# A change to a kernel

A Trainium2 kernel in raw Bass. Each change is traced through the code before it is run; then its result is given, and at the end why.

## The inputs

From the reference program:

~~~python
D_MODEL = 1024
BATCH = 1
SEQ = 512
DEPTH = 2
DEC_BATCH = 8
DEC_SEQ = 1
PAST_LEN = 4096
PAGE_SIZE = 128
N_A_LAYERS = DEPTH // 2
N_B_LAYERS = DEPTH - N_A_LAYERS
N_DENSE = (DEPTH + 1) // 2
N_MOE = DEPTH // 2
DN_HEADS = 6
DN_DK = 128
DN_DV = 128
DN_QK_DIM = DN_HEADS * DN_DK
DN_V_DIM = DN_HEADS * DN_DV
CONV_W = 4
CONV_DIM = 2 * DN_QK_DIM + DN_V_DIM
CHUNK = 64
MLA_HEADS = 6
Q_LORA = 384
KV_LORA = 256
QK_NOPE = 128
QK_ROPE = 64
V_HEAD = 128
ROPE_THETA = 10000.0
Q_BLOCK = 128
MLA_SCALE = (QK_NOPE + QK_ROPE) ** -0.5
N_MEM = 256
MEM_HEADS = 4
MEM_HD = 64
MEM_DIM = MEM_HEADS * MEM_HD
MIX_WIDTH = DN_V_DIM + MEM_DIM
IN_A = CONV_DIM + DN_V_DIM + 2 * DN_HEADS + MEM_DIM
IN_B = Q_LORA + MEM_DIM
D_FF = 2816
N_EXPERTS = 8
TOP_K = 2
D_FF_E = 1408
EPS = 1e-6
kernel_name = "yoco_gdn_mla_memory_decoder_step"
F32 = jnp.float32
~~~

The reference program's inputs, by name, type and shape:

~~~text
x_prompt: float32 [1, 512, 1024]
x_sample: float32 [8, 1, 1024]
cache_mem_k: float32 [2, 8, 256, 4, 64]
cache_mem_v: float32 [2, 8, 256, 4, 64]
cache_ckv: float32 [320, 128, 256]
cache_kpe: float32 [320, 128, 64]
state_delta: float32 [1, 8, 6, 128, 128]
state_conv: float32 [1, 8, 3, 2304]
page_table: int32 [8, 32]
mem_prompt: float32 [1, 256, 1024]
g_mix: float32 [2, 1024]
g_ffn: float32 [2, 1024]
g_final: float32 [1024]
w_in_a: float32 [1, 1024, 3340]
conv_w: float32 [1, 4, 2304]
a_log: float32 [1, 6]
dt_bias: float32 [1, 6]
g_onorm: float32 [1, 128]
w_in_b: float32 [1, 1024, 640]
g_qlora: float32 [1, 384]
w_q_b: float32 [1, 384, 1152]
g_kv: float32 [1024]
w_kv_a: float32 [1024, 320]
g_ckv: float32 [256]
w_uk: float32 [256, 6, 128]
w_uv: float32 [256, 6, 128]
g_mem: float32 [2, 1024]
w_mem_kv: float32 [2, 1024, 512]
w_out: float32 [2, 1024, 1024]
w_gate: float32 [1, 1024, 2816]
w_up: float32 [1, 1024, 2816]
w_down: float32 [1, 2816, 1024]
w_router: float32 [1, 1024, 8]
we_gate: float32 [1, 8, 1024, 1408]
we_up: float32 [1, 8, 1024, 1408]
we_down: float32 [1, 8, 1408, 1024]
~~~

## The kernel

This version passes the check below. Parts that the changes do not touch are left out, as marked.

~~~python
from contextlib import ExitStack
import concourse.bass as bass
from concourse import mybir
F32 = mybir.dt.float32
F32R = mybir.dt.float32r
U8 = mybir.dt.uint8
I32 = mybir.dt.int32
ALU = mybir.AluOpType
ACT = mybir.ActivationFunctionType
X = mybir.AxisListType.X
P = 128
D = 1024
KT = D // P
S = 512
NB = 8
T = S + NB
HALF = T // 2
HALVES = [(0, HALF), (HALF, T)]
NT = S // P
H = 6
HD = 128
CW = 4
QKV = 3 * H
CONV = QKV * HD
IN_A = CONV + H * HD + 2 * H + 256
MEM = 256
MH = 4
MD = 64
QL = 384
KV = 256
ROPE = 64
QH = HD + ROPE
QHP = KV + ROPE
FE = 1408
FB = FE // P
DENSE_PARTS = 2
NE = 8
PAGES = 32
GP = 8
NG = PAGES // GP
PAIRS = NB * PAGES // 2
SP_PAIRS = PAGES // 2
PSLOTS = 8
AHEAD = 2
LAG = 6
WS = 11
DS = 4
DENSE_WS = 8
GU_HIGH, D_HIGH = WS - DENSE_WS, 2
DENSE_USES = [len(range(s, 2 * FB, DENSE_WS)) for s in range(WS)]
DENSE_USES[DENSE_WS:] = [0] * GU_HIGH
BLOCKS = 2 * FB + KT
SPLIT_AHEAD = 2
EXPERT_USES = [6, 5, 6, 5, 4, 4, 6, 6]
EPS = 1e-6
MLA_SCALE = QH ** -0.5
MEM_SCALE = MD ** -0.5
UW = 3 + S + NB * CW
CONVW = UW - 3
LEVELS = 7
SEL = 2 * H
NORM_MIX0, NORM_FFN0, NORM_KV, NORM_MIX1, NORM_FFN1, NORM_FINAL = range(6)
GAIN = {NORM_MIX0: 0, NORM_MIX1: 1, NORM_FFN0: 2, NORM_FFN1: 3, NORM_FINAL: 4, NORM_KV: 5}
GAIN_MEM = 6
SLOTS = 176
ROWS = SLOTS // 2
PASSES = (2 * T + NE * (SLOTS - 1)) // SLOTS
ZROWS = -(-(PASSES + 1) * SLOTS // P)
ZFILL = 4
ZCOLS = 256
NGAIN = 8
NEG = -1e30
def build(nc, a, o):
    (y_prompt, y_sample, p_delta, p_conv, p_ckv, p_kpe, p_mem_k, p_mem_v, s_delta, s_conv, s_ckv, s_kpe) = o
    with ExitStack() as ctx:
        def sb(name, shape, dt=F32):
            return ctx.enter_context(nc.sbuf_tensor(name, shape, dt))[:]
        base = {}
        def fixed(name, shape, dt=F32):
            t = sb(name, shape, dt)
            base[name] = nc.sbuf_base - t.free_size() * 4
            return t
        def rounded(name, shape, over, at=0):
            return nc.alloc_sbuf_tensor_at(name, [P] + list(shape), F32R, offset=base[over] + at)[:]
        def sem(name):
            return ctx.enter_context(nc.semaphore(name))
        slots = nc.dram_tensor("slots", (ZROWS * P, D), F32).ap()
# ... lines 88 to 92 left out
        CF = sb("CF", [P, 5 * P + NE + PASSES + 1])
        order = CF[:, 5 * P:5 * P + NE]
        numbers = CF[:, 5 * P + NE:-1]
        run = CF[:, 5 * P + NE + PASSES:]
        ident, ones, incl, cmask, rotT = (CF[:, i * P:(i + 1) * P] for i in range(5))
        sel = sb("sel", [SEL, SEL, P])
        gains = sb("gains", [P, KT, NGAIN])
        convw = sb("convw", [P, QKV, 28])
        cnew = sb("cnew", [P, QKV, 11])
        g_on = sb("g_on", [P, 1])
        g_ql = sb("g_ql", [P, 3])
# ... lines 104 to 107 left out
        dtb = sb("dtb", [P, H])
        epst = sb("epst", [P, 2])
        wba = sb("wba", [P, KT, 2 * H])
        wrt = sb("wrt", [P, KT, NE])
# ... lines 112 to 118 left out
        def bit(*shape):
            n = 1
            for k in shape:
                n *= k
            v = small[:, taken[0]:taken[0] + n]
            taken[0] += n
            if len(shape) == 2:
                v = v.rearrange("p (a b) -> p a b", a=shape[0])
            if len(shape) == 3:
                v = v.rearrange("p (a b c) -> p a b c", a=shape[0], b=shape[1])
            return v
# ... lines 130 to 157 left out
        BGT = rstd[0:2 * H, :]
        arena_bytes = 102960
        arena = fixed("arena", [P, arena_bytes // 4])
        def place(at, *shape):
            n = 1
            for s in shape:
                n *= s
            assert at % 4 == 0 and at + 4 * n <= arena_bytes, (at, shape)
            v = arena[:, at // 4:at // 4 + n]
            if len(shape) == 2:
                v = v.rearrange("p (a b) -> p a b", a=shape[0])
            if len(shape) == 3:
                v = v.rearrange("p (a b c) -> p a b c", a=shape[0], b=shape[1])
            return v, at + 4 * n
        xtok, q = place(0, 5, D)
        gtok, q = place(q, D)
        cvtok, q = place(q, CONV)
        mtok, q = place(q, 2, D)
        mnT, q = place(q, 2, KT, MEM)
        mscr, q = place(q, D)
        kvT, q = place(q, 2, 4, MEM)
        mkt, q = place(q, 2, 2, MEM)
        qkv, q = place(0, QKV, T)
        zs, q = place(q, H, T)
        mq0, q = place(q, 2, T)
        gdn0 = q
        U, q = place(q, 2, UW + 1)
        Y, q = place(q, 2, CONVW)
        Einv, q = place(gdn0, 3, S)
        nWT, q = place(q, 3, S)
        QKT, q = place(q, 3, S)
        LT, q = place(q, 3, S)
        Dinv, q = place(q, 3, S)
        Xs, q = place(q, 3, S)
        cout, _ = place(q, 2, 512)
        EG, q = place(q, S)
        DT, q = place(q, S)
        t1, _ = place(q, S)
        kbg, q = place(q, S)
        vn, q = place(q, 3, P)
        St, q = place(q, 3, P)
        lmw, q = place(q, 2 * LEVELS * P // 4)
        lmask = lmw.bitcast(U8).rearrange("p (l j) -> p l j", l=2 * LEVELS)
        sqb, q = place(gdn0, 2, T)
        nrb, q = place(q, 2, T)
        Ssb, q = place(q, 2, NB * P)
        ktok, q = place(q, H * P)
        kmask, q = place(q, NB, P)
        D_RING = arena_bytes // 32 * 32 - DS * FB * P * 4
        d_ring, q = place(D_RING, DS, FB * P)
        def placed(name, q, *shape):
            _, end = place(q, *shape)
            return rounded(name, shape, "arena", q), end
# ... lines 211 to 262 left out
        def mem_space(at):
            Pm, q = place(at, 2, NT, MEM)
            PTm, q = place(q, 2, 2, S)
            Kb, q = place(q, 2, 2, MEM)
            prod, q = place(q, 2, MEM)
            Vb, q = place(q, NB, 2, MEM)
            return Pm, PTm, Kb, prod, Vb
        mem_bufs = [mem_space(gdn0), mem_space(mla0)]
        mqs = [mq0, mq1]
        bank = [ctx.enter_context(nc.psum_tensor(f"bank{i}", [P, 512], F32))[:, :] for i in range(8)]
# ... lines 273 to 298 left out
        qkv_ready = sem("qkv_ready")
# ... lines 300 to 306 left out
        l2_sq = sem("l2_sq")
        l2_done = sem("l2_done")
# ... lines 309 to 367 left out
        mem_out = sem("mem_out")
# ... lines 369 to 373 left out
        def page_slot(G):
            k = G % PSLOTS
            if k < NG:
                v = page_slots[:, k, :]
            elif k < PSLOTS - 1:
                v = more_slots[:, k - NG, :]
            else:
                v = w_ring[:, 5:8].rearrange("p s k c -> p (s k c)")
            return v[:, 0:GP * KV].rearrange("p (g c) -> p g c", g=GP), v[:, GP * KV:GP * QHP]
# ... lines 383 to 391 left out
        def claim(pe, key, signal=None, pinned=None):
            b = turn[0] % lanes[0] if pinned is None else pinned
            turn[0] += pinned is None
            n = uses[b]
            uses[b] += 1
            if n:
                pe.wait_ge(bank_free[b], n)
            if signal is None:
                fulls[b] += 1
                signal = bank_full[b], fulls[b]
            result[key] = (b, n) + signal
            return bank[b]
        def full(key):
            return bank_full[result[key][0]]
        def free(key):
            return bank_free[result[key][0]]
        def filled(eng, key):
            b, _, s, v = result[key]
            eng.wait_ge(s, v)
            return bank[b]
        def bank_of(key):
            return bank[result[key][0]]
        def freed(eng, key):
            b, n, _, _ = result[key]
            eng.wait_ge(bank_free[b], n + 1)
        def weights_block(pe, key, rhs, spans):
            s = w_turn[0] % WS
            w_turn[0] += 1
            n = w_uses[s]
            w_uses[s] += 1
            w_order.append((key, s, n))
            pe.wait_ge(w_loaded[s], 16 * (n + 1))
            out = [claim(pe, (key, i), (w_used[s], n + 1)) for i in range(len(spans))]
            for kt in range(KT):
                for i, (lo, hi) in enumerate(spans):
                    mm = pe.matmul(out[i][:, 0:hi - lo], w_ring[:, s, kt, :], rhs[:, kt, lo:hi],
                                   start=(kt == 0), stop=(kt == KT - 1))
            mm.then_inc(w_used[s], 1)
        def block_parts(m):
            if m < 2 * FB:
                return w_ring[:, m % DENSE_WS], w_low[:, m % DENSE_WS], gu_high[:, m % GU_HIGH]
            i = m - 2 * FB
            return d_ring[:, i % DS], d_low[:, i % DS], d_high[:, i % D_HIGH]
        def block_used(eng, e, m, back=0):
            f0, w0, d0 = loops["dense"]
            if m < 2 * FB:
                s = m % DENSE_WS
                eng.wait_ge(w_used[s], e * DENSE_USES[s] + w0[s] + m // DENSE_WS + 1 - back * DENSE_USES[s])
            else:
                i = m - 2 * FB
                eng.wait_ge(d_used[i % DS], e * 2 + d0[i % DS] + i // DS + 1 - back * 2)
        def last_in(ring, m):
            first, total = (0, 2 * FB) if m < 2 * FB else (2 * FB, KT)
            i = m - first
            return (m - ring, 0) if i >= ring else (first + max(x for x in range(total) if x % ring == i % ring), 1)
        block = ctx.enter_context(nc.Block())
        @block.tensor
        def _(pe):
            def norm_sum(i, nth, ktiles=KT, src=None):
                src = hT if src is None else src
                pe.wait_ge(sq_done, nth)
                for hf, (lo, hi) in enumerate(HALVES):
                    b = claim(pe, ("ssq", i, hf))
                    for kt in range(ktiles):
                        mm = pe.matmul(b[:, 0:HALF], ones, src[:, kt, lo:hi], start=(kt == 0), stop=(kt == ktiles - 1))
                    mm.then_inc(full(("ssq", i, hf)), 1)
# ... lines 458 to 475 left out
            b = claim(pe, "convw")
            for j in range(QKV):
                mm = pe.transpose(b[:, j * 28:(j + 1) * 28], cvtok[0:28, j * P:(j + 1) * P], ident[0:28, 0:28])
            mm.then_inc(full("convw"), 1)
# ... lines 480 to 499 left out
            norm_sum(NORM_MIX0, KT)
            pe.wait_ge(h_ready, KT)
            pe.wait_ge(small_in, 112)
            b = claim(pe, "ba")
            for t in range(NT + 1):
                n = P if t < NT else NB
                for kt in range(KT):
                    mm = pe.matmul(b[0:n, t * SEL:(t + 1) * SEL], hT[:, kt, t * P:t * P + n], wba[:, kt, :],
                                   start=(kt == 0), stop=(kt == KT - 1))
            mm.then_inc(full("ba"), 1)
            for blk in range(QKV + H + 2):
                weights_block(pe, ("a", blk), hT, HALVES)
                if blk == 2:
                    pe.wait_ge(g_ready, 1)
                    b = claim(pe, "gcum")
                    pe.matmul(b[:, 0:NT * H], incl, gg[:, 0:NT, :], start=True, stop=True).then_inc(full("gcum"), 1)
                if blk == 4:
                    pe.wait_ge(bg_ready, 1)
                    b = claim(pe, "bgT")
                    for c in range(NT):
                        mm = pe.transpose(b[0:SEL, c * P:(c + 1) * P], BG[:, c, :], ident)
                    mm.then_inc(full("bgT"), 1)
                    b = claim(pe, "bgTs")
                    pe.transpose(b[0:SEL, 0:NB], BG[0:NB, NT, :], ident[0:NB, 0:NB]).then_inc(full("bgTs"), 1)
                if blk == 6:
                    freed(pe, "bgT")
                    freed(pe, "bgTs")
                    b = claim(pe, "bgs")
                    for r in range(SEL):
                        mm = pe.matmul(b[:, r * NB:(r + 1) * NB], sel[:, r, :], BGT[:, S:T], start=True, stop=True)
                    mm.then_inc(full("bgs"), 1)
            pe.wait_ge(cnew_ready, QKV)
            for g in range(5):
                n = min(4, QKV - 4 * g)
                b = claim(pe, ("cn", g))
                for j in range(n):
                    mm = pe.transpose(b[0:11, j * P:(j + 1) * P], cnew[:, 4 * g + j, :], ident)
                mm.then_inc(full(("cn", g)), 1)
            for blk in range(2 * H):
                pe.wait_ge(l2_sq, blk + 1)
                for hf, (lo, hi) in enumerate(HALVES):
                    b = claim(pe, ("l2", blk, hf))
                    pe.matmul(b[:, 0:HALF], ones, sqb[:, blk % 2, lo:hi], start=True, stop=True)\
                      .then_inc(full(("l2", blk, hf)), 1)
            pe.wait_ge(l2_done, 2 * H)
            for grp in range(2):
                heads = [3 * grp + i for i in range(3)]
                for h in heads:
                    b = claim(pe, ("row_b", h))
                    pe.matmul(b, sel[:, h, :], BGT[:, 0:S], start=True, stop=True).then_inc(full(("row_b", h)), 1)
                    b = claim(pe, ("row_g", h))
                    pe.matmul(b, sel[:, H + h, :], BGT[:, 0:S], start=True, stop=True).then_inc(full(("row_g", h)), 1)
                    b = claim(pe, ("kk", h))
                    for c in range(NT):
                        k = qkv[:, H + h, c * P:(c + 1) * P]
                        mm = pe.matmul(b[:, c * P:(c + 1) * P], k, k, start=True, stop=True)
                    mm.then_inc(full(("kk", h)), 1)
                    b = claim(pe, ("qk", h))
                    for c in range(NT):
                        mm = pe.matmul(b[:, c * P:(c + 1) * P], qkv[:, H + h, c * P:(c + 1) * P],
                                       qkv[:, h, c * P:(c + 1) * P], start=True, stop=True)
                    mm.then_inc(full(("qk", h)), 1)
                for lv in range(LEVELS):
# ... lines 563 to 588 left out
                for i, h in enumerate(heads):
                    b = claim(pe, ("kt", h))
                    for c in range(NT):
                        mm = pe.transpose(b[:, c * P:(c + 1) * P], qkv[:, H + h, c * P:(c + 1) * P], ident)
                    mm.then_inc(full(("kt", h)), 1)
                    b = claim(pe, ("vt", h))
# ... lines 595 to 635 left out
            b = claim(pe, "qkd")
            pe.matmul(b[:, 0:H * NB], ones, qkp, start=True, stop=True).then_inc(full("qkd"), 1)
            for h in range(H):
                pe.wait_ge(states_in[h % 2], 16 * (h // 2 + 1))
# ... lines 640 to 664 left out
                def scores(m):
                    r = slice((m % 2) * MD, (m % 2) * MD + MD)
                    for j in range(2):
                        b = claim(pe, ("ms", l, m, j))
                        for i in range(2):
                            t = 2 * j + i
                            mm = pe.matmul(b[:, i * MEM:(i + 1) * MEM], mq[r, m // 2, t * P:(t + 1) * P],
                                           memkT[r, l, m // 2, :], start=True, stop=True)
                        mm.then_inc(full(("ms", l, m, j)), 1)
# ... lines 674 to 720 left out
            def mixer_out(l):
                for blk in range(KT):
                    weights_block(pe, ("o", l, blk), hT, HALVES)
            def product(outs, w_low, w_high, x_lows, x_highs, first, last):
                for out, x in zip(outs, x_highs):
                    pe.matmul(out, w_high, x, start=first, stop=False)
                for out, x in zip(outs, x_lows):
                    pe.matmul(out, w_high, x, start=False, stop=False)
                for out, x in zip(outs, x_highs):
                    mm = pe.matmul(out, w_low, x, start=False, stop=last)
                return mm
# ... lines 732 to 787 left out
            for hf, (lo, hi) in enumerate(HALVES):
                b = claim(pe, ("kper", hf))
                pe.matmul(b[:, 0:HALF], rotT, raw[:, 2, lo:hi], start=True, stop=True).then_inc(full(("kper", hf)), 1)
            norm_sum("ql", 3 * KT + 5, 3, sq1)
            pe.wait_ge(kv_ready, 1)
# ... lines 793 to 808 left out
            for j in range(3):
# ... lines 810 to 815 left out
                for hf, (lo, hi) in enumerate(HALVES):
                    freed(pe, ("qp", j, hf))
                    b = claim(pe, ("qpr", j, hf))
                    pe.matmul(b[:, 0:HALF], rotT, sq1[:, j, lo:hi], start=True, stop=True).then_inc(full(("qpr", j, hf)), 1)
            pe.wait_ge(wkv_in, 32)
            pe.wait_ge(qp_ready, 3)
# ... lines 822 to 833 left out
            def attention_scores(h):
                freed(pe, ("kn", h))
                r = slice((h % 2) * ROPE, (h % 2) * ROPE + ROPE)
                for t in range(NT):
                    n = (t + 1) * P
                    b = claim(pe, ("as", h, t))
                    pe.matmul(b[:, 0:n], qn[:, h, t * P:n], knT[:, h, 0:n], start=True, stop=False)
                    pe.matmul(b[:, 0:n], qp[r, h // 2, t * P:n], kpeT[r, 0:n], start=False, stop=True)\
                      .then_inc(full(("as", h, t)), 1)
# ... lines 843 to 879 left out
            for ct in range(2):
                pe.matmul(b[:, 0:NB * H], ones, ownp[:, ct, :], start=(ct == 0), stop=False)
            pe.matmul(b[:, 0:NB * H], ones[0:ROPE, :], ownp[0:ROPE, 2, :], start=False, stop=True).then_inc(full("own"), 1)
            def turn_pair(k):
                G, j = divmod(k, GP // 2)
# ... lines 885 to 896 left out
            def summed_values(n):
                freed(pe, ("pv", n))
                b = claim(pe, ("pvT", n))
                for ct in range(2):
                    mm = pe.transpose(b[:, ct * H:(ct + 1) * H], pvs[0:H, ct * P:(ct + 1) * P], ident[0:H, 0:H])
                mm.then_inc(full(("pvT", n)), 1)
# ... lines 903 to 907 left out
            for k in range(PAIRS + SP_PAIRS + LAG):
# ... lines 909 to 915 left out
                if 0 <= before < NB and at == 3:
                    pe.wait_ge(pdiag_ready, before + 1)
                    b = claim(pe, ("pmB", before))
                    pe.matmul(b[:, 0:H], ones[0:H, :], pdiag[0:H, :], start=True, stop=True).then_inc(full(("pmB", before)), 1)
                v = k - SP_PAIRS - LAG
                if 0 <= v:
# ... lines 922 to 927 left out
                def value_product(i, ct):
                    if v >= 0:
                        mm = pe.matmul(pv[0:H, ct * P:(ct + 1) * P], Pp2[:, sample % 2, (2 * vpair + i) * H:(2 * vpair + i + 1) * H],
                                       values[:, 2 * vj + i, ct * P:(ct + 1) * P], start=(vpair == 0 and i == 0 and ct == 0),
                                       stop=(vpair == SP_PAIRS - 1 and i == 1), skip_group_check=True)
                        if i and ct and vj == GP // 2 - 1:
                            mm.then_inc(groups_used, 1)
# ... lines 935 to 952 left out
                if v >= 0:
                    n, pair = sample, vpair
                    if pair == 1:
                        pe.wait_ge(psum_ready, n + 1)
                        b = claim(pe, ("ptot", n))
                        pe.matmul(b[:, 0:H], ones, psums, start=True, stop=True).then_inc(full(("ptot", n)), 1)
                    if pair == 2 and n:
                        summed_values(n - 1)
# ... lines 961 to 1000 left out
            def expert_tokens(g, b):
                for j in range(2):
                    for r in range(2):
                        mm = pe.transpose(b[:, j * SLOTS + r * ROWS:j * SLOTS + (r + 1) * ROWS],
                                          hrow[0:ROWS, r, (2 * g + j) * P:(2 * g + j + 1) * P], ident[0:ROWS, 0:ROWS])
                mm.then_inc(hx, 1)
# ... lines 1007 to 1035 left out
                    def results(i):
                        bk = 6 + i % 2
                        pe.wait_ge(bank_free[4 + i % 2], p * 4 + f0[4 + i % 2] + i // 2 + 1)
                        pe.wait_ge(bank_free[bk], p * per[bk] + f0[bk] + 2 + i // 2)
                        for r in range(2):
                            mm = pe.transpose(bank[bk][0:ROWS, r * P:(r + 1) * P], yTe[:, i, r * ROWS:(r + 1) * ROWS], ident)
                        mm.then_inc(yx, 1)
# ... lines 1043 to 1055 left out
        def _(dve):
            steps = [0]
            def link(ins):
                steps[0] += 1
                ins.then_inc(dve_step, 1)
                dve.wait_ge(dve_step, steps[0])
            def norm(i, g, nth, new=True):
                if new:
                    freed(dve, ("ssq", i, 1))
                    link(dve.reciprocal(rstd, rstd))
                for kt in range(KT):
                    dve.scalar_tensor_tensor(out=hT[:, kt, :], in0=xT[:, kt, :], scalar=gains[:, kt, GAIN[g]:GAIN[g] + 1],
                                             in1=rstd, op0=ALU.mult, op1=ALU.mult).then_inc(h_ready, 1)
# ... lines 1069 to 1085 left out
            dve.wait_ge(page_rows_ready, 1)
            link(dve.tensor_scalar(page_f, page_f, float(P // GP), run, ALU.mult, ALU.add))
            dve.tensor_copy(page_rows, page_f).then_inc(page_rows_ready, 1)
            b = filled(dve, "convw")
            dve.tensor_copy(convw.rearrange("p a b -> p (a b)"), b[:, 0:QKV * 28]).then_inc(free("convw"), 1)
            for kt in range(KT):
                b = filled(dve, ("xT", kt))
# ... lines 1093 to 1098 left out
            def gate_inputs():
                b = filled(dve, "ba")
                dve.wait_ge(zeros, 3)
                dve.tensor_copy(GB[:, 0:NT, :], b[:, 0:NT * SEL].rearrange("p (a b) -> p a b", a=NT))
                link(dve.tensor_copy(GB[0:NB, NT, :], b[0:NB, NT * SEL:(NT + 1) * SEL]))
                dve.engine_nop().then_inc(free("ba"), 1)
                dve.wait_ge(small_in, 112)
                link(dve.tensor_tensor(A1, GB[:, :, H:SEL], dtb.unsqueeze(1).to_broadcast([P, 5, H]), ALU.add))
                dve.scalar_tensor_tensor(out=AB, in0=A1, scalar=-1.0, in1=A1, op0=ALU.mult, op1=ALU.max).then_inc(gate_in, 1)
            def gate_values():
                dve.wait_ge(gate_ex, 4)
                link(dve.scalar_tensor_tensor(out=A1, in0=A1, scalar=0.0, in1=E1, op0=ALU.max, op1=ALU.add))
                link(dve.tensor_scalar(EB, EB, 1.0, None, ALU.add))
                dve.scalar_tensor_tensor(out=gg, in0=A1, scalar=-1.0, in1=EA.unsqueeze(1).to_broadcast([P, 5, H]),
                                         op0=ALU.mult, op1=ALU.mult).then_inc(g_ready, 1)
                dve.wait_ge(g_ready, 1)
                link(dve.reciprocal(BG[:, :, 0:H], EB))
                link(dve.tensor_copy(BG[0:NB, NT, H:SEL], gg[0:NB, NT, :]))
            def gate_sums():
                b = filled(dve, "gcum")
                dve.tensor_copy(BG[:, 0:NT, H:SEL], b[:, 0:NT * H].rearrange("p (a b) -> p a b", a=NT)).then_inc(free("gcum"), 1)
                freed(dve, "gcum")
                dve.engine_nop().then_inc(bg_ready, 1)
            def gate_rows():
                filled(dve, "bgT")
                dve.tensor_copy(BGT[:, 0:S], bank_of("bgT")[0:SEL, :]).then_inc(free("bgT"), 1)
                filled(dve, "bgTs")
                dve.tensor_copy(BGT[:, S:T], bank_of("bgTs")[0:SEL, 0:NB]).then_inc(free("bgTs"), 1)
                dve.wait_ge(egc_ready, 1)
                link(dve.tensor_tensor(begc, BG[:, 0:NT, 0:H], egc, ALU.mult))
            gate_inputs()
            for blk in range(QKV):
                u, y = U[:, blk % 2, :], Y[:, blk % 2, :]
                freed(dve, (("a", blk), 1))
                freed(dve, (("a", blk), 0))
                dve.wait_ge(upad, 2 + blk + 1)
                if blk >= 2:
                    dve.wait_ge(qkv_ready, 2 * (blk - 1))
                for j in range(CW):
                    tap = convw[:, blk, 24 + j:25 + j]
                    if j == 0:
                        dve.tensor_scalar(y, u[:, 0:CONVW], tap, None, ALU.mult).then_inc(conv_y, 1)
                    else:
                        dve.wait_ge(conv_y, CW * blk + j)
                        dve.scalar_tensor_tensor(out=y, in0=u[:, j:j + CONVW], scalar=tap, in1=y, op0=ALU.mult,
                                                 op1=ALU.add).then_inc(conv_y, 1)
                if blk == 0:
                    gate_values()
                if blk == 3:
                    gate_sums()
                if blk == 5:
                    gate_rows()
            for blk in range(2 * H):
                freed(dve, ("l2", blk, 1))
                link(dve.reciprocal(nrb[:, blk % 2, :], nrb[:, blk % 2, :]))
                dve.tensor_tensor(qkv[:, blk, :], qkv[:, blk, :], nrb[:, blk % 2, :], ALU.mult).then_inc(l2_done, 1)
            dve.wait_ge(l2_done, 2 * H)
            dve.tensor_tensor(qkp, qkv[:, 0:H, S:T], qkv[:, H:2 * H, S:T], ALU.mult).then_inc(qk_prod, 1)
            bc4 = [P, NT, P]
            dve.wait_ge(mem_out, 128)
            for grp in range(2):
                heads = [3 * grp + i for i in range(3)]
                for i, h in enumerate(heads):
                    dve.wait_ge(eg_ready, h + 1)
                    b = filled(dve, ("row_g", h))
                    for c in range(NT):
                        dve.tensor_scalar(DT[:, c * P:(c + 1) * P], b[:, c * P:(c + 1) * P], BG[:, c, H + h:H + h + 1], 0.0,
                                          ALU.subtract, ALU.min)
# ... lines 1167 to 1186 left out
                        def pick(key, dst, m):
                            b = filled(dve, key)
                            dve.copy_predicated(out=dst.rearrange("p (c i) -> p c i", c=NT),
                                                mask=lmask[:, m, :].unsqueeze(1).to_broadcast(bc4),
                                                data=b.rearrange("p (c i) -> p c i", c=NT)).then_inc(free(key), 1)
# ... lines 1192 to 1289 left out
            def add_to_stream(key, blk, hf):
                b = filled(dve, key)
                lo, hi = HALVES[hf]
                dve.tensor_tensor(xT[:, blk, lo:hi], xT[:, blk, lo:hi], b[:, 0:HALF], ALU.add).then_inc(free(key), 1)
            def dense_mixer(name, parts):
                f0, w0, d0 = loops[name]
                per = [8] * 4 + [7] * 4
                with dve.Fori(0, parts) as e:
                    def low_part(m):
                        raw_block, low, top = block_parts(m)
                        dve.wait_ge(high, e * BLOCKS + m + 1)
                        dve.tensor_tensor(low, raw_block, top.bitcast(F32), ALU.subtract).then_inc(split, 1)
# ... lines 1302 to 1345 left out
            def rotate(dst, src, keys, signal):
                for hf, (lo, hi) in enumerate(HALVES):
                    b = filled(dve, keys[hf])
                    dve.tensor_tensor(rot[:, lo:hi], b[:, 0:HALF], cs[:, 1, lo:hi], ALU.mult).then_inc(free(keys[hf]), 1)
                link(dve.tensor_tensor(dst, src, cs[:, 0, :], ALU.mult))
                freed(dve, keys[1])
                freed(dve, keys[0])
                dve.tensor_tensor(dst, dst, rot, ALU.add).then_inc(signal, 1)
# ... lines 1354 to 1404 left out
            def turned(k):
                if k % 2 == 0:
                    b = filled(dve, ("ckt", k))
                    dve.tensor_copy(ckT[:, k % (AHEAD + 1), :], b).then_inc(free(("ckt", k)), 1)
# ... lines 1409 to 1466 left out
            def over(v):
                return v.unsqueeze(2).to_broadcast([P, 5, NE])
# ... lines 1469 to 1542 left out
            for t in range(NT + 1):
                n = P if t < NT else NB
                y1 = back[0:n, 2 * t, :]
                dve.wait_ge(rooted, t + 1)
                link(dve.reciprocal(outss[0:n, t:t + 1], outss[0:n, t:t + 1]))
                dve.scalar_tensor_tensor(out=y1, in0=y1, scalar=outss[0:n, t:t + 1], in1=gfin[0:n, :],
                                         op0=ALU.mult, op1=ALU.mult).then_inc(normed, 1)
        @block.scalar
        def _(act):
            steps = [0]
            def link(ins):
                steps[0] += 1
                ins.then_inc(act_step, 1)
                act.wait_ge(act_step, steps[0])
            def copy(key, dst, src=None, func=ACT.Copy, scale=1.0):
                b = filled(act, key)
                act.activation(dst, b[:, 0:dst.free_size()] if src is None else src(b), func, scale=scale).then_inc(free(key), 1)
            def squares(ready):
                for kt in range(KT):
                    ready(kt)
                    act.activation(hT[:, kt, :], xT[:, kt, :], ACT.Square).then_inc(sq_done, 1)
            def rms(i, n):
                for hf, (lo, hi) in enumerate(HALVES):
                    b = filled(act, ("ssq", i, hf))
                    act.activation(rstd[:, lo:hi], b[:, 0:HALF], ACT.Sqrt, bias=epst[:, 0:1], scale=1.0 / n)\
                       .then_inc(free(("ssq", i, hf)), 1)
            act.wait_ge(mem_in, 32)
            for t in range(2):
                act.activation(mscr, mtok[:, t, :], ACT.Square, accum_out=memss[:, t:t + 1]).then_inc(mem_sq, 1)
                act.wait_ge(mem_sq, t + 1)
            act.wait_ge(zeros, 3)
            act.activation(memss, memss, ACT.Sqrt, bias=epst[:, 0:1], scale=1.0 / D).then_inc(mem_sq, 1)
            freed(act, "xTs")
            squares(lambda kt: None)
            for l in range(2):
                for blk in range(4):
                    copy((("kv", l, blk), 0), memkT[:, l, blk, :] if blk < 2 else kvT[:, l, blk, :])
                for t in range(2):
                    b = filled(act, ("mtok", l, t))
                    act.activation(mkt[:, l, t, :], b[:, 0:MEM], ACT.Copy)
                    act.activation(memv[:, l, t, :], b[:, MEM:2 * MEM], ACT.Copy).then_inc(free(("mtok", l, t)), 1)
            rms(NORM_MIX0, D)
            def silu(blk):
                act.wait_ge(conv_y, CW * (blk + 1))
                y = Y[:, blk % 2, :]
                act.activation(qkv[:, blk, 0:S], y[:, 0:S], ACT.Silu).then_inc(qkv_ready, 1)
                act.activation(qkv[:, blk, S:T], y[:, S + 3::CW], ACT.Silu).then_inc(qkv_ready, 1)
            for blk in range(QKV + H + 2):
                keys = [(("a", blk), hf) for hf in range(2)]
                if blk < QKV:
                    u = U[:, blk % 2, :]
                    if blk >= 2:
                        act.wait_ge(conv_y, CW * (blk - 1))
                        act.wait_ge(cnew_ready, blk - 1)
                    copy(keys[0], u[:, 3:3 + HALF])
                    b = filled(act, keys[1])
                    act.activation(u[:, 3 + HALF:3 + S], b[:, 0:S - HALF], ACT.Copy)
                    act.activation(u[:, S + 6:UW:CW], b[:, S - HALF:HALF], ACT.Copy).then_inc(free(keys[1]), 1)
                elif blk < QKV + H:
                    for hf, (lo, hi) in enumerate(HALVES):
                        copy(keys[hf], zs[:, blk - QKV, lo:hi], func=ACT.Silu)
                else:
                    for hf, (lo, hi) in enumerate(HALVES):
                        copy(keys[hf], mq0[:, blk - QKV - H, lo:hi])
                if blk == 0:
                    act.wait_ge(gate_in, 1)
                    act.activation(E1, AB, ACT.Exp, scale=-1.0).then_inc(gate_ex, 1)
                    act.wait_ge(gate_ex, 1)
                    act.activation(E1, E1, ACT.Ln, bias=ones[:, 0:1]).then_inc(gate_ex, 1)
                    act.activation(EB, GB[:, :, 0:H], ACT.Exp, scale=-1.0).then_inc(gate_ex, 1)
                    act.activation(EA, alog, ACT.Exp).then_inc(gate_ex, 1)
                if 1 <= blk <= QKV:
                    silu(blk - 1)
                if blk == 5:
                    act.wait_ge(bg_ready, 1)
                    act.activation(egc, BG[:, 0:NT, H:SEL], ACT.Exp).then_inc(egc_ready, 1)
                if blk == 7:
                    b = filled(act, "bgs")
                    act.activation(bsamp.rearrange("p a b -> p (a b)"), b[:, 0:SEL * NB], ACT.Copy)
                    act.activation(egs.rearrange("p a b -> p (a b)"), b[:, H * NB:SEL * NB], ACT.Exp).then_inc(free("bgs"), 1)
            for g in range(5):
                n = min(4, QKV - 4 * g) * P
                if g >= 2:
                    act.wait_ge(co_out[g % 2], 32 * (g // 2))
                b = filled(act, ("cn", g))
                act.activation(cout[0:11, g % 2, 0:n], b[0:11, 0:n], ACT.Copy).then_inc(free(("cn", g)), 1)
            def l2_root(blk):
                q = blk < H
                if blk >= 2:
                    act.wait_ge(l2_done, blk - 1)
                for hf, (lo, hi) in enumerate(HALVES):
                    b = filled(act, ("l2", blk, hf))
                    act.activation(nrb[:, blk % 2, lo:hi], b[:, 0:HALF], ACT.Sqrt, bias=epst[:, 1:2] if q else epst[:, 0:1],
                                   scale=float(HD) if q else 1.0).then_inc(free(("l2", blk, hf)), 1)
            act.wait_ge(conv_y, CW * QKV)
            act.wait_ge(cnew_ready, QKV)
            act.wait_ge(qkv_ready, 2 * QKV)
            for blk in range(2 * H):
                if blk >= 2:
                    filled(act, ("l2", blk - 2, 1))
                act.activation(sqb[:, blk % 2, :], qkv[:, blk, :], ACT.Square).then_inc(l2_sq, 1)
                if blk:
                    l2_root(blk - 1)
            l2_root(2 * H - 1)
            for grp in range(2):
                heads = [3 * grp + i for i in range(3)]
                for i, h in enumerate(heads):
                    b = filled(act, ("row_g", h))
                    if h == 0:
                        act.wait_ge(co_out[0], 96)
                        act.wait_ge(co_out[1], 64)
                    else:
                        act.wait_ge(qg_ready, h)
                        act.wait_ge(glx_ready, h)
                    act.activation(EG, b, ACT.Exp).then_inc(eg_ready, 1)
                    freed(act, ("row_g", h))
# ... lines 1659 to 1663 left out
                for i, h in enumerate(heads):
                    b = filled(act, ("vt", h))
                    for c in range(NT):
                        cc = slice(c * P, (c + 1) * P)
                        ins = act.activation(qkv[:, 2 * H + h, cc], b[:, cc], ACT.Copy, scale=BG[:, c, h:h + 1])
                    ins.then_inc(free(("vt", h)), 1)
                    copy(("wT", h), nWT[:, i, :], scale=-1.0)
                for c in range(NT):
                    for i, h in enumerate(heads):
# ... lines 1673 to 1679 left out
            def head_root(h):
                if h >= 2:
                    act.wait_ge(on_done, h - 1)
                for hf, (lo, hi) in enumerate(HALVES):
                    b = filled(act, ("on", h, hf))
                    act.activation(nrb[:, h % 2, lo:hi], b[:, 0:HALF], ACT.Sqrt, bias=epst[:, 0:1], scale=1.0 / HD)\
                       .then_inc(free(("on", h, hf)), 1)
            for h in range(H):
                freed(act, ("outer", h, 1))
                if h >= 2:
                    filled(act, ("on", h - 2, 1))
                act.activation(sqb[:, h % 2, :], hT[:, h, :], ACT.Square).then_inc(on_sq, 1)
                if h:
                    head_root(h - 1)
# ... lines 1694 to 1696 left out
                def exps(m):
                    for j in range(2):
                        act.wait_ge(ms_max, 8 * l + 2 * m + j + 1)
                        if m >= 2:
                            filled(act, ("mpt", l, m - 2, 1))
                        b = filled(act, ("ms", l, m, j))
                        for i in range(2):
                            ins = act.activation(Pm[:, m % 2, 2 * j + i, :], b[:, i * MEM:(i + 1) * MEM], ACT.Exp,
                                                 bias=mmax[:, m, j, i:i + 1], scale=MEM_SCALE, accum_out=msum[:, m, j, i:i + 1])
                        ins.then_inc(free(("ms", l, m, j)), 1)
# ... lines 1707 to 1721 left out
            def dense_mixer(name, parts):
                f0, w0, d0 = loops[name]
                per = [8] * 4 + [7] * 4
                with act.Fori(0, parts) as e:
                    def high_part(m):
                        raw_block, _, top = block_parts(m)
                        if m < 2 * FB:
                            s = m % DENSE_WS
                            act.wait_ge(w_loaded[s], e * 16 * DENSE_USES[s] + 16 * (w0[s] + m // DENSE_WS + 1))
                        else:
                            i = m - 2 * FB
                            act.wait_ge(d_loaded[i % DS], e * 32 + 16 * (d0[i % DS] + i // DS))
                        last, back = last_in(GU_HIGH if m < 2 * FB else D_HIGH, m)
                        block_used(act, e, last, back)
                        act.activation(top, raw_block, ACT.Copy).then_inc(high, 1)
                    for m in range(SPLIT_AHEAD):
                        high_part(m)
                    for m in range(BLOCKS):
                        if m + SPLIT_AHEAD < BLOCKS:
                            high_part(m + SPLIT_AHEAD)
                        if m < 2 * FB and m % 2 == 0:
# ... lines 1743 to 1745 left out
                            for hf, (lo, hi) in enumerate(HALVES):
                                j = 4 * f + hf
                                act.activation(sg[:, f % 2, lo:hi], bank[j % 8][:, 0:HALF], ACT.Silu).then_inc(bank_free[j % 8], 1)
            act.wait_ge(on_done, H)
            act.wait_ge(sd_out[0], 16 * H // 2)
# ... lines 1751 to 1767 left out
            for j in range(2):
                act.activation(sq1[:, j, :], raw[:, j, :], ACT.Square).then_inc(sq_done, 1)
            for blk in range(5):
                for hf, (lo, hi) in enumerate(HALVES):
# ... lines 1772 to 1775 left out
            for j in range(3):
                act.activation(sq1[:, j, :], qlr[:, j, :], ACT.Square).then_inc(sq_done, 1)
            act.wait_ge(kv_ready, 1)
            rms("ql", QL)
# ... lines 1780 to 1802 left out
            def turned(k):
                if k % (GP // 2) == 0:
                    copy(("kpt", k // (GP // 2)), kpT[:, k // (GP // 2) % 2, :])
                if k % 2:
                    copy(("ckt", k), ckT[:, k % (AHEAD + 1), :])
            for k in range(AHEAD):
                turned(k)
            for k in range(PAIRS + SP_PAIRS + LAG + 2):
# ... lines 1811 to 1818 left out
                if 0 <= n < NB and at == 4:
                    freed(act, ("sc", n))
                    act.activation(Pp2[:, n % 2, :], Pp2[:, n % 2, :], ACT.Exp, scale=MLA_SCALE).then_inc(pexp_ready, 1)
                    act.activation(exn2[:, n % 2, :], exn2[:, n % 2, :], ACT.Exp, scale=MLA_SCALE).then_inc(pexp_ready, 1)
            filled(act, (("o", 1, KT - 1), 0))
            squares(lambda kt: freed(act, (("o", 1, kt), 1)))
# ... lines 1825 to 1866 left out
        def _(pool):
            pool.memset(vnt, 0.0).then_inc(act_split, 1)
            pool.memset(GB, 0.0).then_inc(zeros, 1)
            pool.memset(epst[:, 0:1], EPS).then_inc(zeros, 1)
            pool.memset(epst[:, 1:2], EPS * HD).then_inc(zeros, 1)
            mem_out_k = p_mem_k.rearrange("l b (t p) h d -> l (b t) p (h d)", p=P)
            mem_out_v = p_mem_v.rearrange("l b (t p) h d -> l (b t) p (h d)", p=P)
            for l in range(2):
                for t in range(2):
                    freed(pool, ("mtok", l, t))
                    pool.dma_start(mem_out_k[l, t], mkt[:, l, t, :]).then_inc(mem_out, 16)
                    pool.dma_start(mem_out_v[l, t], memv[:, l, t, :]).then_inc(mem_out, 16)
            pool.dma_start(s_conv[0, :, 0:CW - 2, :], a["state_conv"][0, :, 1:CW - 1, :]).then_inc(out_done, 16)
            filled(pool, (("kv", 1, 3), 0))
# ... lines 1881 to 1884 left out
            def pad(blk):
                if blk >= 2:
                    pool.wait_ge(conv_y, CW * (blk - 1))
                pool.tensor_copy(U[:, blk % 2, 3 + S:UW].rearrange("p (n w) -> p n w", w=CW)[:, :, 0:CW - 1],
                                 convw[:, blk, 0:24].rearrange("p (n w) -> p n w", w=CW - 1)).then_inc(upad, 1)
# ... lines 1890 to 1897 left out
            for g in range(5):
# ... lines 1899 to 1902 left out
                pool.dma_start(s_conv[0, :, CW - 2, cols], cout[3:11, g % 2, 0:n]).then_inc(co_out[g % 2], 16)
            pool.wait_ge(l2_done, 2 * H)
            pool.wait_ge(mem_out, 128)
            eye4 = ident.unsqueeze(1).to_broadcast([P, NT, P])
            for grp in range(2):
# ... lines 1908 to 1913 left out
                for i, h in enumerate(heads):
                    pool.wait_ge(eg_ready, h + 1)
                    filled(pool, ("qk", h))
                    pool.tensor_tensor(qkv[:, h, 0:S], qkv[:, h, 0:S], EG, ALU.mult).then_inc(qg_ready, 1)
                for i, h in enumerate(heads):
                    freed(pool, ("ds", h, NT - 1))
# ... lines 1920 to 1982 left out
            def pass_rows(p):
                return slots[bass.ds(p * SLOTS, SLOTS)].rearrange("(r q) c -> q r c", r=2)
# ... lines 1985 to 2003 left out
            for t in range(NT + 1):
# ... lines 2005 to 2007 left out
                else:
                    pool.dma_start(y_sample.rearrange("n s c -> (n s) c"), back[0:NB, 2 * t, :]).then_inc(out_done, 16)
            pool.wait_ge(mem_out, 128)
            pool.wait_ge(co_out[0], 96)
            pool.wait_ge(co_out[1], 64)
# ... lines 2013 to 2019 left out
            def load(dst, src, signal):
                sp.dma_start(dst, src).then_inc(signal, 16)
            def rows(w):
                return w.rearrange("(k p) c -> p k c", p=P)
# ... lines 2024 to 2088 left out
            def memory_rows(l):
                Pm, PTm, Kb, prod, Vb = mem_bufs[l]
                ck = a["cache_mem_k"][l].rearrange("n (t p) h d -> n p t (h d)", p=P)
                cv = a["cache_mem_v"][l].rearrange("n (t p) h d -> n p t (h d)", p=P)
                for n in range(NB):
                    if n >= 2:
                        sp.wait_ge(kb_used, NB * l + n - 1)
                    load(Kb[:, n % 2], ck[n], kb_in[n % 2])
                    load(Vb[:, n], cv[n], v_in)
            def dense_mixer(name, parts, wg, wu, wd):
                f0, w0, d0 = loops[name]
                with sp.Fori(0, parts) as e:
                    for k in range(2 * FB):
                        s = k % DENSE_WS
                        sp.wait_ge(w_used[s], e * DENSE_USES[s] + w0[s] + k // DENSE_WS)
                        load(w_ring[:, s, :, :], (wu if k % 2 else wg)(e, k // 2), w_loaded[s])
                    for i in range(KT):
                        s, r = i % DS, i // DS
                        sp.wait_ge(d_used[s], e * 2 + d0[s] + r)
                        load(d_ring[:, s, :].rearrange("p (f c) -> p f c", f=FB), wd(e, i), d_loaded[s])
# ... lines 2109 to 2151 left out
_INS = ['x_prompt', 'x_sample', 'cache_mem_k', 'cache_mem_v', 'cache_ckv', 'cache_kpe', 'state_delta', 'state_conv',
# ... lines 2153 to 2155 left out
_OUTS = [(1, S, D), (NB, 1, D), (1, 1, H, HD, HD), (1, 1, CW - 1, CONV), (1, S, KV), (1, S, ROPE),
         (2, 1, MEM, MH, MD), (2, 1, MEM, MH, MD), (1, NB, H, HD, HD), (1, NB, CW - 1, CONV), (NB, 1, KV), (NB, 1, ROPE)]
def constants():
# ... lines 2159 to 2185 left out
    cos, sin = np.tile(np.cos(ang), (4, 1)), np.tile(np.sin(ang), (4, 1))
    rope = np.concatenate([cos, sin], 1).astype(np.float32)
    return {"const_f32": f, "const_sel": sel.reshape(SEL, -1), "const_masks": masks.reshape(P, -1).view(np.int32), "const_rope": rope}
def kernel(**inputs):
    import numpy as np
    import concourse.bacc as bacc
    from concourse.bass_utils import run_bass_kernel_spmd
    nc = bacc.Bacc("TRN2", target_bir_lowering=False, num_devices=1)
    arrays = {f"in_{n}": np.ascontiguousarray(inputs[n]) for n in _INS}
    arrays.update({f"in_{n}": v for n, v in constants().items()})
    aps = {n[3:]: nc.dram_tensor(n, v.shape, mybir.dt.from_np(v.dtype), kind="ExternalInput").ap() for n, v in arrays.items()}
    outs = [nc.dram_tensor(f"out_{i}", s, F32, kind="ExternalOutput").ap() for i, s in enumerate(_OUTS)]
    build(nc, aps, outs)
    r = run_bass_kernel_spmd(nc, [arrays], core_ids=[0])
    return tuple(r.results[0][f"out_{i}"] for i in range(len(_OUTS)))
~~~

## The check

Each version is built for the chip and then run in the instruction-level simulator with its race detector on. The run must end, and the outputs must be finite and agree with the reference within bounds. A version can fail by a data race, a semaphore race, a deadlock, NaN or inf, wrong values, a read of memory that it has not written, or a refusal by the build. The simulator fills memory that was never written with NaN and refuses most reads of bytes that still belong to an earlier tile. The race detector takes semaphore waits and drains, with what follows from them, as order. Queue order serves between TensorE's matmuls and transposes, except in the row-tile case below; on another engine it does not order a compute instruction's write after an earlier compute instruction's read, whatever the distance. It also counts as data races, when nothing orders them, two engines on one PSUM bank and 32-partition quadrant, reads included; two matmuls from different row tiles of one tiling mode into one bank and quadrant; and two Pool instructions in which different Q7 cores both read or both write the same 16 partitions, the cores being counted from each operand's start partition. A wait on an engine's compute instruction covers its earlier compute instructions. Most reads of SBUF or PSUM bytes last written under another tensor's name are refused, padding included.

## Change 1, to the kernel above

~~~diff
--- before.py
+++ after.py
@@ -59,6 +59,7 @@
 CONVW = UW - 3
 LEVELS = 7
 SEL = 2 * H
+LENGTH_AT = [6, 9, 12, 15] + [QKV + i for i in range(2 * H - 4)]
 NORM_MIX0, NORM_FFN0, NORM_KV, NORM_MIX1, NORM_FFN1, NORM_FINAL = range(6)
 GAIN = {NORM_MIX0: 0, NORM_MIX1: 1, NORM_FFN0: 2, NORM_FFN1: 3, NORM_FINAL: 4, NORM_KV: 5}
 GAIN_MEM = 6
@@ -183,6 +184,8 @@
         gdn0 = q
         U, q = place(q, 2, UW + 1)
         Y, q = place(q, 2, CONVW)
+        sq0, q = place(q, 2, T)
+        nr0, q = place(q, 2, T)
         Einv, q = place(gdn0, 3, S)
         nWT, q = place(q, 3, S)
         QKT, q = place(q, 3, S)
@@ -509,6 +512,13 @@
             mm.then_inc(full("ba"), 1)
             for blk in range(QKV + H + 2):
                 weights_block(pe, ("a", blk), hT, HALVES)
+                if blk in LENGTH_AT:
+                    i = LENGTH_AT.index(blk)
+                    pe.wait_ge(l2_sq, i + 1)
+                    for hf, (lo, hi) in enumerate(HALVES):
+                        b = claim(pe, ("l2", i, hf))
+                        pe.matmul(b[:, 0:HALF], ones, sq0[:, i % 2, lo:hi], start=True, stop=True)\
+                          .then_inc(full(("l2", i, hf)), 1)
                 if blk == 2:
                     pe.wait_ge(g_ready, 1)
                     b = claim(pe, "gcum")
@@ -535,12 +545,6 @@
                 for j in range(n):
                     mm = pe.transpose(b[0:11, j * P:(j + 1) * P], cnew[:, 4 * g + j, :], ident)
                 mm.then_inc(full(("cn", g)), 1)
-            for blk in range(2 * H):
-                pe.wait_ge(l2_sq, blk + 1)
-                for hf, (lo, hi) in enumerate(HALVES):
-                    b = claim(pe, ("l2", blk, hf))
-                    pe.matmul(b[:, 0:HALF], ones, sqb[:, blk % 2, lo:hi], start=True, stop=True)\
-                      .then_inc(full(("l2", blk, hf)), 1)
             pe.wait_ge(l2_done, 2 * H)
             for grp in range(2):
                 heads = [3 * grp + i for i in range(3)]
@@ -1126,6 +1130,10 @@
                 dve.tensor_copy(BGT[:, S:T], bank_of("bgTs")[0:SEL, 0:NB]).then_inc(free("bgTs"), 1)
                 dve.wait_ge(egc_ready, 1)
                 link(dve.tensor_tensor(begc, BG[:, 0:NT, 0:H], egc, ALU.mult))
+            def unit_length(blk):
+                freed(dve, ("l2", blk, 1))
+                link(dve.reciprocal(nr0[:, blk % 2, :], nr0[:, blk % 2, :]))
+                dve.tensor_tensor(qkv[:, blk, :], qkv[:, blk, :], nr0[:, blk % 2, :], ALU.mult).then_inc(l2_done, 1)
             gate_inputs()
             for blk in range(QKV):
                 u, y = U[:, blk % 2, :], Y[:, blk % 2, :]
@@ -1148,10 +1156,11 @@
                     gate_sums()
                 if blk == 5:
                     gate_rows()
+                if blk - 2 in LENGTH_AT:
+                    unit_length(LENGTH_AT.index(blk - 2))
             for blk in range(2 * H):
-                freed(dve, ("l2", blk, 1))
-                link(dve.reciprocal(nrb[:, blk % 2, :], nrb[:, blk % 2, :]))
-                dve.tensor_tensor(qkv[:, blk, :], qkv[:, blk, :], nrb[:, blk % 2, :], ALU.mult).then_inc(l2_done, 1)
+                if LENGTH_AT[blk] + 2 >= QKV:
+                    unit_length(blk)
             dve.wait_ge(l2_done, 2 * H)
             dve.tensor_tensor(qkp, qkv[:, 0:H, S:T], qkv[:, H:2 * H, S:T], ALU.mult).then_inc(qk_prod, 1)
             bc4 = [P, NT, P]
@@ -1587,6 +1596,14 @@
                 y = Y[:, blk % 2, :]
                 act.activation(qkv[:, blk, 0:S], y[:, 0:S], ACT.Silu).then_inc(qkv_ready, 1)
                 act.activation(qkv[:, blk, S:T], y[:, S + 3::CW], ACT.Silu).then_inc(qkv_ready, 1)
+            def l2_root(blk):
+                q = blk < H
+                if blk >= 2:
+                    act.wait_ge(l2_done, blk - 1)
+                for hf, (lo, hi) in enumerate(HALVES):
+                    b = filled(act, ("l2", blk, hf))
+                    act.activation(nr0[:, blk % 2, lo:hi], b[:, 0:HALF], ACT.Sqrt, bias=epst[:, 1:2] if q else epst[:, 0:1],
+                                   scale=float(HD) if q else 1.0).then_inc(free(("l2", blk, hf)), 1)
             for blk in range(QKV + H + 2):
                 keys = [(("a", blk), hf) for hf in range(2)]
                 if blk < QKV:
@@ -1613,6 +1630,14 @@
                     act.activation(EA, alog, ACT.Exp).then_inc(gate_ex, 1)
                 if 1 <= blk <= QKV:
                     silu(blk - 1)
+                if blk - 1 in LENGTH_AT:
+                    l2_root(LENGTH_AT.index(blk - 1))
+                if blk + 1 in LENGTH_AT:
+                    i = LENGTH_AT.index(blk + 1)
+                    if i >= 2:
+                        filled(act, ("l2", i - 2, 1))
+                    act.wait_ge(qkv_ready, 2 * (i + 1))
+                    act.activation(sq0[:, i % 2, :], qkv[:, i, :], ACT.Square).then_inc(l2_sq, 1)
                 if blk == 5:
                     act.wait_ge(bg_ready, 1)
                     act.activation(egc, BG[:, 0:NT, H:SEL], ACT.Exp).then_inc(egc_ready, 1)
@@ -1620,30 +1645,16 @@
                     b = filled(act, "bgs")
                     act.activation(bsamp.rearrange("p a b -> p (a b)"), b[:, 0:SEL * NB], ACT.Copy)
                     act.activation(egs.rearrange("p a b -> p (a b)"), b[:, H * NB:SEL * NB], ACT.Exp).then_inc(free("bgs"), 1)
+            l2_root(2 * H - 1)
             for g in range(5):
                 n = min(4, QKV - 4 * g) * P
                 if g >= 2:
                     act.wait_ge(co_out[g % 2], 32 * (g // 2))
                 b = filled(act, ("cn", g))
                 act.activation(cout[0:11, g % 2, 0:n], b[0:11, 0:n], ACT.Copy).then_inc(free(("cn", g)), 1)
-            def l2_root(blk):
-                q = blk < H
-                if blk >= 2:
-                    act.wait_ge(l2_done, blk - 1)
-                for hf, (lo, hi) in enumerate(HALVES):
-                    b = filled(act, ("l2", blk, hf))
-                    act.activation(nrb[:, blk % 2, lo:hi], b[:, 0:HALF], ACT.Sqrt, bias=epst[:, 1:2] if q else epst[:, 0:1],
-                                   scale=float(HD) if q else 1.0).then_inc(free(("l2", blk, hf)), 1)
             act.wait_ge(conv_y, CW * QKV)
             act.wait_ge(cnew_ready, QKV)
             act.wait_ge(qkv_ready, 2 * QKV)
-            for blk in range(2 * H):
-                if blk >= 2:
-                    filled(act, ("l2", blk - 2, 1))
-                act.activation(sqb[:, blk % 2, :], qkv[:, blk, :], ACT.Square).then_inc(l2_sq, 1)
-                if blk:
-                    l2_root(blk - 1)
-            l2_root(2 * H - 1)
             for grp in range(2):
                 heads = [3 * grp + i for i in range(3)]
                 for i, h in enumerate(heads):
~~~

### Trace

**1. The diff, hunk by hunk.**
- `LENGTH_AT = [6, 9, 12, 15] + [QKV + i ...]`: QKV = 18 and 2H-4 = 8, so the list is [6, 9, 12, 15, 18, ..., 25], twelve entries.
- Arena: new `sq0` and `nr0`, each `place(q, 2, T)`, after `Y`.
- PE: the twelve pairs of "l2" matmuls move into the block loop and read `sq0`; the later loop goes.
- DVE: `unit_length` on `nr0`, called at block LENGTH_AT+2 or after the loop.
- ACT: `l2_root` moves up and writes `nr0`; squares go to `sq0` inside the loop; the old loop goes, and `l2_root(2 * H - 1)` follows the loop.
- Semaphores touched: `l2_sq`, `l2_done`, `qkv_ready`, and the bank counters through `claim`.

**2. Trip indices.** The loop runs blk 0..25. ACT squares i at blk LENGTH_AT[i]-1, PE sums it at LENGTH_AT[i], and ACT takes the root at LENGTH_AT[i]+1. For i=11 these are 24, 25 and after the loop, where `l2_root(2 * H - 1)` stands. DVE handles i=0..3 at blk 8, 11, 14, 17. The rest have LENGTH_AT+2 >= 18 and run after its loop. Each i occurs once on each engine, in ascending order.

**3. Can PE and ACT wait on each other?**
- First trip: PE after block 6 waits `l2_sq` 1. ACT posts it at blk 5 after copying block 5 and `silu(4)`. Its `act.wait_ge(qkv_ready, 2)` was met by `silu(0)` at blk 1. The square stands before the `bg_ready` wait, so it needs nothing from there.
- Root 0 at ACT blk 7 needs only PE's work after block 6.
- Middle trip: i=5 is squared at ACT blk 18, after `filled(act, ("l2", 3, 1))`, posted after PE block 15. Root 4 at blk 19 needs `l2_done` 3, which is DVE `unit_length(2)` at blk 14. Root 6 at blk 21 needs `l2_done` 5, which is `unit_length(4)`; that needs root 4 at ACT blk 19.
- Last trip: i=11 is squared at ACT blk 24 after root 9 was taken at blk 23 (same trip in code order: blk 24 takes root 9's successor).

**4. Correction to the last line of step 3.** At blk 24 `blk - 1` is 23, whose index is 9, so root 9 is taken at blk 24 itself, then the square for i=11 waits on `("l2", 9, 1)`, already filled. Root 10 is taken at blk 25 and root 11 after the loop. PE's block 25 sum needs `l2_sq` 12 from ACT blk 24. The chain advances; no cycle appears.

**5. Banks.** Claims rotate, and ACT empties "a" and "l2" banks in nearly PE's order: a6, a7, l2 0, bgs at blk 7. PE at most waits for a bank that ACT reaches without PE's next block. The "bgs" claim waits for `gate_rows` at DVE blk 5, which needs `egc_ready` from ACT blk 5. That closes.

**6. Reuse of `sq0` and `nr0` among themselves.** The square for i overwrites slot i%2 after `filled(act, ("l2", i - 2, 1))`, which is PE's second matmul reading that slot. The root for i overwrites `nr0` after `l2_done >= i-1`, DVE's multiply for i-2. DVE scales `qkv[:, i]` only after the root, which follows PE, which follows the ACT square that read it. All ordered.

**7. Which older bytes lie under the new buffers?** In bytes per partition:
- Early layout: `xtok` 0-20480, `gtok` to 24576, `cvtok` (2304·4 = 9216) to 33792, `mtok` to 41984, `mnT` (16384) to 58368, `mscr` to 62464, `kvT` (8192) to 70656, `mkt` (4096) to 74752.
- New layout: `qkv` (18·520·4 = 37440), `zs` 12480 to 49920, `mq0` 4160 to 54080 = gdn0. `U` (2·548·4 = 4384) to 58464. `Y` (2·544·4 = 4352) to 62816. `sq0` to 66976, `nr0` to 71136.

The arena end at 102960 is far off, so space holds. `sq0` and most of `nr0` cover `kvT`. `nr0` passes 70656, so its last 480 bytes cover the start of `mkt`. The old `sqb` and `nrb` sat at 54080-62400 and touched neither.

**8. `kvT` under `sq0` and `nr0`: is its last reader ordered?** The PE transposes of `("mtok", l, t)` are the consumers that the printed lines point to. ACT executes `b = filled(act, ("mtok", l, t))` for all four before `rms(NORM_MIX0, D)`, ahead of the block loop. ACT's later writes therefore follow those reads.

**9. `mkt` under `nr0`: is its last reader ordered?** `mkt[:, 0, 0, :]` occupies 70656-71680. `nr0[:, 1, :]` occupies 69056-71136; its second half (columns 260..519) occupies 70096-71136. So columns 400..519 of `nr0[:, 1]` are `mkt[:, 0, 0, 0:120]`.

The reader is `pool.dma_start(mem_out_k[l, t], mkt[:, l, t, :]).then_inc(mem_out, 16)`, issued after `freed(pool, ("mtok", l, t))`. The first writer is ACT's `l2_root(1)` at blk 10, half 1.

What ACT waits for before it: `conv_y`, `cnew_ready`, `gate_ex`, `bg_ready`, "bgs" and the "a" and "l2" banks. None is `mem_out`. Could a chain through Pool carry it? `upad` and `cnew_ready` come from Pool instructions after the issue of the DMA, but issue is not completion. The Trainium skill's DMA page says the ordering available is the completion semaphore, at its full increment.

The printed waits on `mem_out` are `dve.wait_ge(mem_out, 128)` after all twelve `unit_length` calls, `pool.wait_ge(mem_out, 128)` after `l2_done` reaches 12, and one at the kernel's end. All stand after the ACT write. The two earlier ones guard tiles such as `QKT` (66368-72512), which covers part of `mkt`.

Pool's lines 1881-1884 and 1890-1897 are left out. They serve `U` and the convolution state, whose bytes never reached `mkt`, and no printed line suggests a `mem_out` wait there.

DVE's reciprocal in `unit_length(1)` writes the same bytes, equally unordered against the DMA.

**10. Remaining places.** Operands are fp32 SBUF or PSUM, legal for ACT, DVE and PE. Every column of `sq0` and `nr0` read was written by the same trip's square or root. The removed loops carried `filled` and `l2_done` waits that reappear; ACT's `conv_y`, `cnew_ready` and `qkv_ready` waits stay. `cout` at 90944 is clear of the new buffers.

**11. Weighing.** No deadlock, wrong index or unwritten read was found. The one fault is the ACT write of `nr0[:, 1, 260:520]` against the outgoing DMA read of `mkt[:, 0, 0, :]`, with `mem_out` waited for only later. In time the DMA likely finishes long before, so values would stay right; yet nothing printed orders the pair on any schedule. Forecast: the race detector reports a data race at block 10's root.

Verdict before the run: it fails with a data race (chance of passing: 5 in 100).

### Result

The version failed with a data race.

~~~text
RaceCondition: Single-core race (core 0)
WRITE(arena) without proper synchronization with prior op READ(arena) that updates mem_out to 16, but this WRITE only waited on mem_out >= 0. The prior op is SDMA packets on SWDGE queue 0 (qPoolDynamic) engines 0,1,2,3,4,5,6,7,8,9,10,11,12,13,14,15 (#0 on engine 0).
Prior Instruction I-12840 :  PL DMACopy wait:S[bank_free3]>=3 out=[dt.float32@out_6_set:[[256, 128], [1, 256]]] in=[dt.float32@arena_set+17664:[[25740, 128], [1, 256]]] queue=qPoolDynamic mode=Copy oob_is_err=True cce_op=AluOpType.bypass single_packet=False ant_dge_precooked=False  update:S[mem_out]+=16
Current Instruction I-11234 : ACT Activation wait:S[bank_full1]>=6 out=[dt.float32@arena_set+17524:[[25740, 128], [1, 260]]] in=[dt.float32@bank1_set:[[512, 128], [1, 260]], dt.float32@epst_set+1:[[2, 128], [1, 1]], 128, 0] func=ActivationFunctionType.Sqrt  update:S[bank_free1]++1
~~~

## Trying a fix

Step 9 found this fault. The message's write starts at element 17524 (byte 70096, `nr0[:, 1, 260:520]`); its earlier DMA read starts at 17664 (byte 70656, `mkt[:, 0, 0, :]`). ACT must wait for all eight `mem_out` DMAs before its first write to that slot.

~~~diff
--- before.py
+++ after.py
@@ -1599,4 +1599,6 @@
             def l2_root(blk):
                 q = blk < H
+                if blk == 1:
+                    act.wait_ge(mem_out, 128)
                 if blk >= 2:
                     act.wait_ge(l2_done, blk - 1)
~~~

Four pairs of DMAs add 16 each, so 128 is the full count and no increment stays uncounted. Every later write to `nr0[:, 1]`, the DVE reciprocal included, follows this ACT wait. Pool issues the DMAs needing only `mtok` banks that ACT frees before its block loop, so no cycle is likely. The remaining risk is an overlap or bank wait in left-out lines that the first fault hid. Chance of passing: 86 in 100.

The patched version passed the check.

The run confirms that `act.wait_ge(mem_out, 128)` before root 1 ends the race, and that the check then shows no other fault; the patched version was not run on a chip. It cures the fault.

"Four pairs of DMAs add 16 each" is wrong: each DMA adds 16, a pair 32. "Before its first write to that slot" is too early: the first half touches no `mkt`, so the wait could precede the second half alone.

The patch gives up overlap of root 1 with unfinished `mem_out` transfers.

## Why change 1 failed

The rule is the race detector's, and the Trainium skill's DMA page agrees: the full completion increment says that a DMA is done, its issue does not, so Pool's issue of it does not order its read before a compute instruction's later write. Before the change `nrb` stayed below `mkt`, and `dve.wait_ge(mem_out, 128)` and its Pool twin stand before the head loops, whose tiles such as `QKT` cover `mkt` (the lines that write `QKT` are left out).

On a chip, if the DMA were still reading, part of `mkt` could be overwritten before the DMA sent it to `p_mem_k`; the same missing order exists there (not run).

The trace in hindsight. The forecast was right, and step 9 decided it.

Step 3 has "root 9 was taken at blk 23"; it is blk 24, as step 4 says. Its "blk 24 takes root 9's successor" is wrong too: root 10 is taken at blk 25. Step 5 says the "bgs" claim waits for `gate_rows`, "which needs `egc_ready`"; the `bgT` and `bgTs` frees come before `dve.wait_ge(egc_ready, 1)`, so that claim needs no `egc_ready`. The conclusion stands.

Step 8 on `kvT` and step 9 on Pool's omitted lines rested on left-out code; the message confirms for step 9 that no `mem_out` wait reached ACT, and the patched version's pass bears step 8 out. Step 9's list of ACT's waits leaves out `gate_in`, `qkv_ready` and those before the block loop; none of them is `mem_out`. The DVE reciprocal of step 9 stays in the patched version, ordered there behind ACT's wait through `freed(dve, ("l2", blk, 1))`. The patched version's pass found no deadlock in the new order.

To carry over. When a buffer in a shared arena is used earlier or placed elsewhere, add up its bytes against every old tenant, outgoing DMAs included. For such a DMA, look for a wait for the full count of its completion semaphore that is ordered before the first new write to the shared bytes.
